# A change to a kernel

A Trainium2 kernel in Tile. Each change is traced through the code before it is run; then its result is given, and at the end why.

## The inputs

From the reference program:

~~~python
D_MODEL = 1024
BATCH = 1
SEQ = 1024
DEPTH = 1
CHUNK = 64
P_DIM = 256
SB_HEAD_DIM = 64
SB_WIDTH = 3 * D_MODEL // 8
SB_HEADS = SB_WIDTH // SB_HEAD_DIM
SB_QBLOCK = 128
ML_HEADS = 4
ML_WIDTH = 3 * D_MODEL // 8
ML_HEAD_DIM = ML_WIDTH // ML_HEADS
CONV_K = 4
SGU_WIDTH = D_MODEL - SB_WIDTH - ML_WIDTH
SGU_GROUPS = 4
SGU_GROUP_DIM = SGU_WIDTH // SGU_GROUPS
SGU_BLOCK = 128
IN_SPLITS = (SB_WIDTH, SB_WIDTH, SB_WIDTH, ML_WIDTH, ML_WIDTH, ML_WIDTH, ML_WIDTH, ML_HEADS, ML_HEADS, SGU_WIDTH, SGU_WIDTH)
N_IN = 3 * SB_WIDTH + 4 * ML_WIDTH + 2 * ML_HEADS + 2 * SGU_WIDTH
N_GROUPS = 4
EXPERTS_PER_GROUP = 8
N_EXPERTS = N_GROUPS * EXPERTS_PER_GROUP
TOP_K = 2
D_EXPERT = D_MODEL // 4
MOE_BLOCK = 512
EPS = 1e-6
kernel_name = "hymba_style_sb_mlstm_gmlp_hmoe_ple"
F32 = jnp.float32
~~~

The reference program's inputs, by name, type and shape:

~~~text
x: float32 [1, 1024, 1024]
p: float32 [1, 1, 1024, 256]
norm1_g: float32 [1, 1024]
w_in: float32 [1, 1024, 3208]
conv_w: float32 [1, 4, 768]
conv_b: float32 [1, 768]
igate_b: float32 [1, 4]
fgate_b: float32 [1, 4]
mnorm_g: float32 [1, 384]
sb_out_g: float32 [1, 384]
sgu_ln_g: float32 [1, 256]
sgu_ln_b: float32 [1, 256]
sgu_w: float32 [1, 4, 128, 128]
sgu_b: float32 [1, 4, 128]
sgu_out_g: float32 [1, 256]
w_out: float32 [1, 1024, 1024]
norm2_g: float32 [1, 1024]
router_gw: float32 [1, 1024, 4]
router_gb: float32 [1, 4]
router_ew: float32 [1, 1024, 32]
router_eb: float32 [1, 32]
w_gate: float32 [1, 32, 1024, 256]
w_up: float32 [1, 32, 1024, 256]
w_down: float32 [1, 32, 256, 1024]
ple_norm_g: float32 [1, 1024]
ple_gate_w: float32 [1, 1024, 1024]
ple_proj_w: float32 [1, 256, 1024]
final_g: float32 [1024]
~~~

## The kernel

This version passes the check below. Parts that the changes do not touch are left out, as marked.

~~~python
import math
from contextlib import ExitStack
import concourse.bass as bass
import concourse.tile as tile
from concourse import mybir
from concourse.bass import ds
from concourse.masks import make_identity
from concourse._compat import with_exitstack
F32 = mybir.dt.float32
F16 = mybir.dt.float16
I32 = mybir.dt.int32
AF = mybir.ActivationFunctionType
OP = mybir.AluOpType
# ... lines 14 to 16 left out
P = 128
S = 1024
D = 1024
NT = S // P
KT = D // P
EPS = 1e-6
SW = 64.0
ISW = 1.0 / SW
# ... lines 25 to 27 left out
HM = 4
# ... lines 29 to 31 left out
NG = 4
# ... lines 33 to 35 left out
NE = 32
EPG = 8
DE = 256
CAP = 128
BIG = 1 << 20
# ... lines 41 to 81 stand in the diff
def hybrid_kernel(ctx, tc, x, p, norm1_g, w_in, conv_w, conv_b, igate_b, fgate_b, mnorm_g, sb_out_g,
                  sgu_ln_g, sgu_ln_b, sgu_w, sgu_b, sgu_out_g, w_out, norm2_g,
                  router_gw, router_gb, router_ew, router_eb, w_gate, w_up, w_down,
                  ple_norm_g, ple_gate_w, ple_proj_w, final_g, out, dbg=None, stop=99):
    nc = tc.nc
    dbg = dbg or {}
    def pool(c, name, bufs=1, side="left", space=None):
        kw = {"space": space} if space is not None else {"side": side, "reuse_waits": "tile"}
        return c.enter_context(tc.tile_pool(name=name, bufs=bufs, **kw))
    const = pool(ctx, "const")
    dram = pool(ctx, "dram", space=DRAM)
    ps = pool(ctx, "ps", 1, space=PSUM)
    small = pool(ctx, "small", 4)
    jk = const.tile([P, D], F16, name="jk")
    turn = {}
    def bank(which, name, dt=F32, n=512):
        i = turn.get(which, 0)
        turn[which] = i + 1
        b = which[i % len(which)]
        return ps.tile([P, n], dt, tag="b" + b, name=name)
# ... lines 102 to 104 left out
    def rows(src, n):
        return bass.AP(tensor=src.tensor, offset=src.offset, ap=[[0, P], [1, n]])
    def rsq(ms, n, cnt, name, tag):
        a = small.tile([P, n], F32, name=name + "a", tag=tag + "a")
        nc.vector.tensor_scalar(a, ms, 1.0 / cnt, EPS, op0=OP.mult, op1=OP.add)
        r = small.tile([P, n], F32, name=name + "r", tag=tag + "r")
        nc.gpsimd.tensor_tensor(r, a, nhalf[:, :n], op=OP.pow)
        return r
    def rnorm(src, n, name, tag):
        ms = small.tile([P, 1], F32, name=name, tag=tag + "m")
        nc.scalar.activation(jk[:, :n], src, AF.Square, accum_out=ms)
        return rsq(ms, 1, n, name, tag)
    def split(hi, lo, src, scale):
        nc.scalar.activation(hi, src, AF.Copy, scale=scale)
        nc.vector.scalar_tensor_tensor(lo, src, scale, hi, op0=OP.mult, op1=OP.subtract)
    def mm3(o, a, w, first, last):
        nc.tensor.matmul(o, a[0], w[0], start=first, stop=False)
        nc.tensor.matmul(o, a[0], w[1], start=False, stop=False)
        nc.tensor.matmul(o, a[1], w[0], start=False, stop=last)
    nc.scalar.preload_act_table_set("natural_log_exp_and_others")
    nhalf = const.tile([P, 8], F32, name="nhalf")
    nc.vector.memset(nhalf, -0.5)
    ident = const.tile([P, P], F32, name="ident")
    make_identity(nc, ident)
    identh = const.tile([P, P], F16, name="identh")
    nc.vector.tensor_copy(identh, ident)
    negm = const.tile([P, P], F16, name="negm")
# ... lines 132 to 138 stand in the diff
    tri = const.tile([P, P], F16, name="tri")
    nc.vector.memset(tri, 1.0)
    nc.gpsimd.affine_select(tri, tri, pattern=[[1, P]], compare_op=OP.is_gt, fill=0.0,
                            base=0, channel_multiplier=-1)
    ones = const.tile([P, P], F16, name="ones")
# ... lines 144 to 150 stand in the diff
    zqk = dram.tile([2 * WM, S], F32, name="zqk")
    zvb = dram.tile([S, HM * (DM + 1)], F32, name="zvb")
    zob = dram.tile([S, WM], F32, name="zob")
    zyc = dram.tile([S, WU], F32, name="zyc")
    mxd = dram.tile([NT * HM, P], F32, name="mxd")
    dcd = dram.tile([NT * HM, 1], F32, name="dcd")
    hn2s = dram.tile([S, 2 * D], F16, name="hn2s")
    h2s = dram.tile([S, D], F32, name="h2s")
    perm = dram.tile([S, 4], I32, name="perm")
    tab = dram.tile([S * NE, 4], I32, name="tab")
    ys = dram.tile([2 * S, D], F32, name="ys")
# ... lines 162 to 175 left out
        def tile(self, shape, dt, tag, name=None, bufs=None):
            offs = self.tags[tag]
            self.n[tag] += 1
            return view(offs[(self.n[tag] - 1) % len(offs)], shape, dt)
# ... lines 180 to 184 left out
    def awake(n, which="7"):
        pz = bank(which, f"awake{n}")
        for _ in range(n):
            nc.tensor.matmul(pz[:, :P], tri, ones, start=True, stop=True)
    def load_w(name, cols, tag="wst"):
# ... lines 190 to 192 left out
        parts = []
        def fetch():
            k0 = 2 * len(parts)
            if k0 == KT:
                return
            st = wp.tile([P, 2, NB], F32, tag)
# ... lines 199 to 204 left out
        for _ in wp.tags[tag]:
            fetch()
        return wh, wl, parts, fetch
    def split_w(W):
        def lo(h, l, st):
            nc.vector.scalar_tensor_tensor(l, st, SW, h, op0=OP.mult, op1=OP.subtract)
            W[3]()
        for n in range(KT // 2):
            if n:
                lo(*W[2][n - 1])
            h, l, st = W[2][n]
# ... lines 216 to 229 left out
    def projN(name, W, n, t, halves=True):
# ... lines 231 to 276 left out
    with ExitStack() as cx:
        xp = pool(cx, "xp", 3, "right")
        g1 = xp.tile([P, D], F32, name="g1", bufs=1)
        vrow = xp.tile([64, P], F32, name="vrow", bufs=1)
        nc.vector.memset(vrow, 0.0)
        xs, rs = {}, {}
        def load(t):
            xs[t] = xp.tile([P, D], F32, name=f"x{t}", tag="x")
            nc.sync.dma_start(xs[t], x[0, t * P:(t + 1) * P, :])
        def root(t):
            rs[t] = rnorm(xs[t], D, f"r1_{t}", "n1")
        def norm(t):
            nc.vector.scalar_tensor_tensor(xs[t], xs[t], rs[t], g1, op0=OP.mult, op1=OP.mult)
        def turned(t):
            sl = slice(t * P, t * P + P)
            pts = []
            for k0 in (0, 4):
                pt = bank("56", f"pt{t}{k0}")
                for k in range(4):
                    nc.tensor.transpose(pt[:, k * P:(k + 1) * P], xs[t][:, (k0 + k) * P:(k0 + k + 1) * P], ident)
                pts.append((k0, pt.rearrange("p (k t) -> p k t", t=P)))
            for k0, pt in pts:
                split(hTh[:, k0:k0 + 4, sl], hTl[:, k0:k0 + 4, sl], pt, 1.0)
        def values(t):
            *_, pz = projN(f"pv{t}", WV, WA, t)
            return pz
        def values_out(t, pz):
            split(V[:, t, :, 0, :], V[:, t, :, 1, :], pz[:, :WA].rearrange("p (h d) -> p h d", d=DA), ISW)
        loads = [(vrow[16:40], conv_w[0].rearrange("j (k c) -> (j k) c", c=P)),
                 (vrow[40:46], conv_b[0].rearrange("(k c) -> k c", c=P)), (vrow[46:50], sgu_b[0]),
                 (gy[:, 0:WA], rows(sb_out_g, WA)), (gy[:, WA:WA + WM], rows(mnorm_g, WM)),
                 (gy[:, WA + WM:], rows(sgu_out_g, WU)),
                 (lgb[:, 0], rows(sgu_ln_g, WU)), (lgb[:, 1], rows(sgu_ln_b, WU))]
        def others_turned():
            pv = bank("56", "pvec")
            nc.tensor.transpose(pv[:, :64], vrow, ident[:64, :64])
            nc.vector.tensor_copy(vec, pv[:, :64])
            pt = bank("56", "psw")
# ... lines 315 to 317 left out
        sw = xp.tile([P, NG, P], F32, name="sw", bufs=1)
        load(0)
        nc.scalar.dma_start(g1, rows(norm1_g, D))
        with tc.manual_schedule(engines=FOUR):
# ... lines 322 to 334 left out
            for t in range(NT):
# ... lines 336 to 338 left out
                if t + 1 < NT:
                    turned(t + 1)
                if t + 2 < NT:
                    norm(t + 2)
                values_out(t, pz)
                if t + 3 < NT:
                    load(t + 3)
# ... lines 346 to 351 stand in the diff
                    nc.gpsimd.dma_start(sw, sgu_w[0].rearrange("g t s -> t g s"))
                    nc.vector.memset(sw[0:64, :, 64:128], 0.0)
                    for _ in sp:
                        pass
                if t == 6:
                    others_turned()
                if t % 4 == 3:
                    for mms, then in proj_qk(0, W0, QKS[0], t // 4):
                        *_, pz = mms
# ... lines 361 to 374 left out
    def sgu(i):
        u, vt = uv[:, i, 0], uv[:, i, 1].rearrange("p (g d) -> p g d", g=NG)
        st = u2.tile([P, NG, 6], F32, name=f"st{i}", tag="st")
# ... lines 378 to 433 left out
        nc.scalar.activation(zr, zr, AF.Exp, scale=-1.0)
# ... lines 435 to 474 left out
        nc.scalar.activation(sg, sg, AF.Exp, scale=-1.0)
# ... lines 476 to 483 left out
    def gate_rows():
        R = NT * HM
# ... lines 486 to 494 left out
        pt = bank("012", "grt")
# ... lines 496 to 510 left out
        pt = bank("012", "gre")
# ... lines 512 to 514 left out
        be = mi[:, HM + R:2 * R + HM]
# ... lines 516 to 520 left out
        pt = bank("012", "grm")
# ... lines 522 to 532 left out
        nc.scalar.activation(e3, m0, AF.Exp, scale=-1.0, bias=gb[:, 2:3])
        yield
        pt = bank("012", "grc")
# ... lines 536 to 540 left out
    def w_out_all():
        def fetch(k):
            st = wp.tile([P, D], F32, "wo")
            nc.sync.dma_start(st, w_out[0, k * P:(k + 1) * P, :])
            return st
# ... lines 546 to 551 left out
    class Step:
        def __init__(self, h, i):
            self.h, self.i, self.n = h, i, (i + 1) * P
        def scores(self):
# ... lines 556 to 559 left out
            for s0 in range(0, n, 512):
# ... lines 561 to 563 left out
                last = s0 + m == n
# ... lines 565 to 584 left out
        def turned(self):
            h, i = self.h, self.i
            self.t = []
            for s0 in range(0, i + 1, 4):
                m = min(4, i + 1 - s0)
                pt = bank("56", f"at{h}{i}{s0}")
                for b in range(m):
                    nc.tensor.transpose(pt[:, b * P:(b + 1) * P], self.zc[:, (s0 + b) * P:(s0 + b + 1) * P], ident)
                self.t.append((m, pt))
# ... lines 594 to 616 left out
        def norm(self):
            i = self.i
            r = rnorm(ya[:, i], WA, f"ra{i}", "na")
            yield
            nc.vector.scalar_tensor_tensor(ya[:, i], ya[:, i], r, gy[:, 0:WA], op0=OP.mult, op1=OP.mult)
            tap("y", lambda d: d[i * P:(i + 1) * P, 0:WA], ya[:, i])
    bc = lambda a, n: a.unsqueeze(2).to_broadcast([P, HM, n])
    v97 = lambda a: a[:, :HM * 97].rearrange("p (h d) -> p h d", d=97)
    class Rows:
        def __init__(self, c):
            self.c, self.sl, self.early, self.po = c, slice(c * P, c * P + P), c < 2, {}
        def tile(self, shape, tag, bufs=1):
            if self.early:
                return wp.tile(shape, F32, tag)
            return m3.tile(shape, F32, name=f"{tag}{self.c}", tag=tag, bufs=bufs)
        def bank(self, which, name):
            return bank("012" if self.early else which, name)
# ... lines 634 to 644 left out
        def load_y(self):
            self.yc = self.tile([P, WU], "ycl", 2)
            nc.sync.dma_start(self.yc, zyc[self.sl, :])
# ... lines 648 to 744 left out
        def out_mm(self, nh, j0=0, j1=KT):
# ... lines 746 to 769 left out
            self.hl = o2.tile([P, 2, D], F16, name=f"hl{t}", tag="hl")
# ... lines 771 to 777 left out
        def hidden(self):
            t = self.c
            self.hT = o2.tile([P, 2, KT, P], F16, name=f"h2T{t}", tag="h2T", bufs=1)
            for a in range(2):
                pt = bank("67", f"h2t{t}{a}", F16, 1024)
                for k in range(KT):
                    nc.tensor.transpose(pt[:, k * P:(k + 1) * P], self.hl[:, a, k * P:(k + 1) * P], identh)
                (nc.vector.tensor_copy if a and t < NT - 1 else nc.scalar.copy)(self.hT[:, a], pt.rearrange("p (k t) -> p k t", t=P))
# ... lines 786 to 844 left out
        def slots(self, which="4"):
# ... lines 846 to 858 left out
            slot = sm(NE, "slot")
# ... lines 860 to 866 left out
        def placed(self, which="4"):
            self.slots(which)
            self.send()
        def send(self):
# ... lines 871 to 874 left out
            for k in range(2):
                nc.gpsimd.tensor_copy(si[:, k:k + 1], sf[:, k:k + 1])
                s_ = nc.gpsimd.indirect_dma_start(
# ... lines 878 to 882 left out
    def projections():
# ... lines 884 to 891 left out
        W = load_w(*jobs[0][:2])
        for _ in split_w(W):
# ... lines 894 to 909 left out
        for n, job in enumerate(jobs):
# ... lines 911 to 915 left out
            W = nxt
    KMAP = (0, 1, 2, 6, 3, 4, 5, 7)
    T = [Rows(c) for c in range(NT)]
    with tc.manual_schedule(engines=FOUR):
# ... lines 920 to 922 left out
        done = 0
# ... lines 924 to 984 left out
    lo = pool(cO, "lo", 1, "right")
# ... lines 986 to 1005 left out
    def clear(a):
        nc.sync.dma_start(ys.rearrange("(a q) (b n) -> a q b n", q=P, b=2)[a], zero.unsqueeze(1).to_broadcast([P, 2, 512]))
    wi = lo.tile([P, 4], F32, name="wi")
    nc.gpsimd.iota(wi, pattern=[[-1, 4]], base=4, channel_multiplier=0, allow_small_or_imprecise_dtypes=True)
    ei = lo.tile([P, NE], F32, name="ei")
    nc.gpsimd.iota(ei, pattern=[[1, NE]], base=0, channel_multiplier=0, allow_small_or_imprecise_dtypes=True)
    vals = const.tile([P, NT, 2, 4], I32, name="vals")
# ... lines 1013 to 1020 stand in the diff
    seen = lo.tile([P, 2], F32, name="seen")
    nc.vector.memset(seen, 0.0)
    tok = lo.tile([P, NT], F16, name="tok")
    nc.gpsimd.iota(tok, pattern=[[P, NT]], base=0, channel_multiplier=1, allow_small_or_imprecise_dtypes=True)
    head = const.tile([P, 2], I32, name="head")
    Macc = const.tile([P, NE], F16, name="Macc")
# ... lines 1027 to 1029 left out
    ysc = []
    class Expert:
        def __init__(self, e, w, g, wx=None, tb=None, xg=None):
            self.e, self.w, self.g, self.wx, self.tb, self.xg = e, w, g, wx, tb, xg
            self.st, self.slot, self.xT = [None] * 3, [None] * 3, None
            self.ids = head[:, e:e + 1] if e in (0, 1) else None
        def fetch(self, slot, a, q=nc.sync):
            self.slot[a] = slot
# ... lines 1038 to 1044 stand in the diff
                self.gw = [self.g.tile([P, KT, 2 * DE], F16, name=f"g{p_}{self.e}", tag=f"g{p_}") for p_ in "hl"]
            cs = slice(a * DE, (a + 1) * DE)
            ks = slice(0, KT) if half is None else slice(half * 4, half * 4 + 4)
# ... lines 1048 to 1056 stand in the diff
                self.dw = [self.wx.tile([P, 2, D], F16, name=f"d{p_}{self.e}", tag=f"d{p_}", bufs=NDW) for p_ in "hl"]
            split(self.dw[0], self.dw[1], self.st[2], SW)
            self.free(2)
        def gather(self):
            if self.ids is None:
                self.ids = self.tb[:, 0:1]
            nc.gpsimd.indirect_dma_start(
                out=self.xg.rearrange("p a k n -> p (a k n)"), out_offset=None, in_=hn2s,
                in_offset=bass.IndirectOffsetOnAxis(ap=self.ids, axis=0),
                bounds_check=S - 1, oob_is_err=False)
        def room(self):
            return self.wx.tile([P, 2, KT, P], F16, name=f"xT{self.e}", tag="xT", bufs=1)
        def turned(self):
            self.xT = self.xT or self.room()
            for a in range(2):
                pt = bank("01", f"xt{self.e}{a}", F16, 1024)
                for k in range(KT):
                    nc.tensor.transpose(pt[:, k * P:(k + 1) * P], self.xg[:, a, k], identh)
                (nc.vector.tensor_copy if a else nc.scalar.copy)(self.xT[:, a], pt.rearrange("p (k t) -> p k t", t=P))
        def up(self, a=None):
            if not a:
                self.pg = bank("23", f"pg{self.e}")
            cs = slice(0, 2 * DE) if a is None else slice(a * DE, a * DE + DE)
            for k in range(KT):
# ... lines 1081 to 1095 stand in the diff
            for nh in range(2):
                ns = slice(nh * 512, nh * 512 + 512)
                pd = bank("56", f"pd{self.e}{nh}")
                for k in range(2):
                    mm3(pd, (self.hT[:, 0, k], self.hT[:, 1, k]), (self.dw[0][:, k, ns], self.dw[1][:, k, ns]),
                        k == 0, k == 1)
                self.pd.append(pd)
        def scaled(self):
            self.yo = self.wx.tile([P, D], F32, name=f"yo{self.e}", tag="yo", bufs=1 if self.e == "o" else NYO)
            for nh, pd in enumerate(self.pd):
                nc.scalar.activation(self.yo[:, nh * 512:nh * 512 + 512], pd, AF.Copy, scale=self.tb.bitcast(F32)[:, 2:3])
        def scatter(self):
            s_ = nc.gpsimd.indirect_dma_start(
                out=ys, out_offset=bass.IndirectOffsetOnAxis(ap=self.tb[:, 1:2], axis=0),
                in_=self.yo, in_offset=None, bounds_check=2 * S - 1, oob_is_err=False)
            if self.e != "o":
                for o in ysc:
# ... lines 1113 to 1127 stand in the diff
        def __init__(self):
# ... lines 1129 to 1150 stand in the diff
            e, a = parts.pop(0)
            E[e].fetch(ready.pop(0), a, q)
    feed(len(ready))
    def at_(c, f, *a):
        if 0 <= c < NT:
            getattr(T[c], f)(*a)
    with tc.manual_schedule(engines=FOUR):
        T[0].turned()
# ... lines 1159 to 1214 left out
        T[n].hidden()
# ... lines 1216 to 1219 left out
        T[n].slots("0")
        last = bank("2", "last")[:, 0:2]
        T[n].count(last)
        nc.vector.tensor_tensor(head, seen, last, op=OP.add)
# ... lines 1224 to 1230 stand in the diff
            spare.append(pool(ctx, "ws4").tile([P, 2 * D], F32, name="ws4"))
        ws2 = pool(ctx, "ws2", 1, "right")
# ... lines 1233 to 1247 stand in the diff
            for t in range(NT):
                nc.tensor.matmul(pcn[:, NE:], ones, LE[:, t], start=(t == 0), stop=(t == NT - 1))
            nc.vector.tensor_copy(cnt[:, 0], pcn[0:1, :NE])
            nc.vector.scalar_tensor_tensor(cnt[:, 1], pcn[0:1, NE:], float(-S), cnt[:, 1], op0=OP.mult, op1=OP.add)
            nc.vector.tensor_reduce(mxc, cnt, axis=AX.XY, op=OP.max)
            nc.vector.tensor_copy(mxi, mxc)
            nc.vector.tensor_copy(cnti, cnt[:, 0])
            nc.vector.tensor_copy(done[:, 1:], pcn[:, NE:])
            nc.gpsimd.dma_start(tabs, tab[0:P * NE].rearrange("(q e) c -> q e c", e=NE))
# ... lines 1257 to 1269 stand in the diff
            T[t].weights()
            T[t].send()
        counts()
    def at_e(e, f, *a):
        if 0 <= e < NE:
            getattr(E[e], f)(*a)
# ... lines 1276 to 1283 stand in the diff
            with tc.For_i(0, NE) as e:
                with tc.For_i(0, S // CAP) as b:
                    n_e = nc.values_load(cnti[:, ds(e, 1)], min_val=0, max_val=S)
                    n_b = nc.values_load(least[:, ds(b, 1)], min_val=0, max_val=S)
# ... lines 1288 to 1298 stand in the diff
    def refill(e):
        while retired[0] < KEEP(e) and ready:
            retired[0] += 1
            kept.append(ready.pop(0))
        feed(min(len(ready), len(parts)))
    retired = [0]
# ... lines 1305 to 1311 stand in the diff
        nc.vector.tensor_tensor(R.own[:, :, 1:], LE[:, :, 1:], LE[:, :, :-1], op=OP.subtract)
        nc.gpsimd.memset(R.acc[:, 0], 0.0)
        for t in range(1, NT):
            nc.gpsimd.tensor_tensor(R.acc[:, t], R.acc[:, t - 1], R.own[:, t - 1], op=OP.add)
    def ranked():
        pk = bank("7", "rank")[:, :NT * NE]
        nc.tensor.matmul(pk, tri, R.own.rearrange("p t e -> p (t e)"), start=True, stop=False)
        nc.tensor.matmul(pk, ones, R.acc.rearrange("p t e -> p (t e)"), start=False, stop=True)
        w = R.s[:, D:D + NT * NE].rearrange("p (t e) -> p t e", e=NE)
        nc.vector.tensor_tensor(w, pk.rearrange("p (t e) -> p t e", e=NE),
                                done[:, :NE].unsqueeze(1).to_broadcast([P, NT, NE]), op=OP.add)
        nc.vector.tensor_tensor(w, w, R.own, op=OP.mult)
# ... lines 1324 to 1478 stand in the diff
        'ple_norm_g', 'ple_gate_w', 'ple_proj_w', 'final_g']
_OUTS = [((1, 1024, 1024), 'float32')]
def kernel(**inputs):
# ... lines 1482 to 1488 left out
    for name in _INS:
        a = _np.ascontiguousarray(inputs[name])
        arrays[f"in_{name}_dram"] = a
        args.append(nc.dram_tensor(f"in_{name}_dram", a.shape, _mybir.dt.from_np(a.dtype), kind="ExternalInput").ap())
    for i, (shape, dtype) in enumerate(_OUTS):
        dt = _mybir.dt.from_np(_np.dtype(dtype))
        args.append(nc.dram_tensor(f"out_{i}_dram", shape, dt, kind="ExternalOutput").ap())
# ... lines 1496 to 1500 left out
~~~

## The check

Each version is built for the chip and then run in the instruction-level simulator with its race detector on. The run must end, and the outputs must be finite and agree with the reference within bounds. A version can fail by a data race, a semaphore race, a deadlock, NaN or inf, wrong values, a read of memory that it has not written, or a refusal by the build. The simulator fills memory that was never written with NaN and refuses most reads of bytes that still belong to an earlier tile. Tile gives a tile its slot at its first write; tiles of one tag take their slots in the order in which the code first writes them, while other ready work may be reordered; a deadlock over slots is found when the kernel is built.

## Change 1, to the kernel above

~~~diff
--- before.py
+++ after.py
@@ -41,41 +41,40 @@
 ZCLAMP = 40.0
 NB = WM + 8
 DEBUG=0
-NWS2 = 4
+NWS2 = 5
 NWS3 = 4
-EARLY = 7
+EARLY = 8
 NX = 3
-SEQ = 31
+HS = 16.0
+CUT = 320
 NDW = 2
 NYO = 2
-GW = {7: (0, 1), 8: (2, 3), 9: (4,)}
+GW = {6: (0,), 7: (1,), 8: (2,), 9: (3,), 10: (4,)}
 GLAG = 1
-RANK = 4
+TAIL = 4
+RANK = 2
 SETS = (9, 30)
-TILES = ((11, 13), (14, 16), (17, 19), (21, 23), (25, 27))
-AFTER = (9, 12, 14, 19, 23, 28, 30)
+TILES = ((10, 13), (14, 17), (17, 20), (21, 24), (25, 28))
+AFTER = (8, 12, 14, 19, 23, 28, 30)
 from collections import defaultdict
 _p = defaultdict(list)
 def add(k, *ops): _p[k] += ops
 for t, (L, C) in enumerate(TILES):
     add((L, "turned"), ("load", t))
-    add((L + 1, "hidden"), ("add", t), ("embed", t))
-    add((L + 1, "gate"), ("norm", t))
+    add((L + 1, "late"), ("add", t))
+    add((L + 2, "mid"), ("rms", t))
+    add((L + 2, "late"), ("norm", t))
+    add((L + 2, "mid"), ("embed", t))
     add((C, "up"), ("turned", t))
     for i in range(2):
         add((C + i, "mm"), ("mm", t, i))
+        add((C + i, "emb"), ("emb", t, i))
         add((C + i, "gate"), ("gate", t, i), ("square", t, i))
-    add((C + 2, "up"), ("out", t))
+    add((C + 2, "mid"), ("out", t))
+    add((C + 2, "gate"), ("send", t))
 add((30, "turned"), ("load", 5))
-add((31, "up"), ("embed", 5), ("add", 5))
-add((31, "turned"), ("norm", 5), ("turned", 5), ("mm", 5, 0, "7", "23"))
-add((31, "hidden"), ("load", 6, 1), ("gate", 5, 0), ("square", 5, 0))
-add((NE, 0), ("mm", 5, 1, "4", "23"), ("load", 7, 0, 0), ("embed", 6), ("add", 6), ("norm", 6), ("gate", 5, 1), ("square", 5, 1))
-add((NE, 1), ("turned", 6), ("out", 5), ("mm", 6, 0, "7", "23"), ("embed", 7), ("add", 7), ("gate", 6, 0), ("square", 6, 0), ("norm", 7))
-add((NE, 2), ("mm", 6, 1, "4", "23"), ("turned", 7), ("gate", 6, 1), ("square", 6, 1))
-add((NE, 3), ("mm", 7, 0, "7", "23"), ("out", 6), ("gate", 7, 0), ("square", 7, 0), ("mm", 7, 1, "4", "23"), ("gate", 7, 1), ("square", 7, 1), ("out", 7))
 PLAN = dict(_p)
-KEEP = lambda e: min(8, max(0, e - 2))
+KEEP = lambda e: min(8, max(0, e - 4))
 HALVES = {3: (0,), 4: (1,), 5: (2,), 6: (3,), 7: (4, 5), 8: (6, 7)}
 FOUR = {mybir.EngineType.PE, mybir.EngineType.Activation, mybir.EngineType.DVE, mybir.EngineType.Pool}
 @with_exitstack
@@ -132,7 +131,9 @@
     nc.vector.memset(negm, 0.0)
     nc.gpsimd.affine_select(negm, negm, pattern=[[-1, P]], compare_op=OP.is_gt, fill=-60000.0,
                             base=0, channel_multiplier=1)
-    wmask = const.tile([P, P], F32, name="wmask")
+    wc = const.tile([P, 2 * P], F32, name="wc")
+    COLS = wc[:, P:].rearrange("p (n t h) -> p n t h", n=4, h=HM)
+    wmask = wc[:, :P]
     nc.vector.memset(wmask, 0.0)
     nc.gpsimd.affine_select(wmask, wmask, pattern=[[1, P]], compare_op=OP.is_ge, fill=-1e30,
                             base=0, channel_multiplier=-1)
@@ -144,7 +145,6 @@
     nc.vector.memset(ones, 1.0)
     one1 = const.tile([P, 1], F32, name="one1")
     nc.vector.memset(one1, 1.0)
-    COLS = const.tile([P, 4, NT, HM], F32, name="COLS")
     gv = const.tile([P, 2, 64], F32, name="gv")
     gates = gv[:, 0].rearrange("p (q t h) -> p q t h", q=2, h=HM)
     vec = gv[:, 1]
@@ -346,6 +346,8 @@
                 for _ in range(2 if t == 2 else t < 2):
                     next(sp)
                 if 0 < t < 5:
+                    if t == 1:
+                        nc.gpsimd.dma_start(vrow[50:58], ple_norm_g[0].rearrange("(k c) -> k c", c=P))
                     for o, src in loads[2 * t - 2:2 * t]:
                         nc.gpsimd.dma_start(o, src)
                 if t == 3:
@@ -1013,8 +1015,10 @@
     for k in range(2):
         nc.gpsimd.iota(vals[:, :, k, 0], pattern=[[P, NT]], base=0, channel_multiplier=1)
         nc.gpsimd.iota(vals[:, :, k, 1], pattern=[[2 * P, NT]], base=k, channel_multiplier=2)
-    nc.gpsimd.memset(vals[:, :, :, 3:4], 0)
     vf32 = vals.bitcast(F32)
+    nc.gpsimd.memset(vals[:, :, 1, 3:4], 0)
+    g3 = vf32[:, :, 0, 3]
+    nc.vector.tensor_scalar(g3, vec[:, 50:58], SW, None, op0=OP.mult)
     places = lo.tile([P, P], F16, name="places")
     nc.gpsimd.iota(places, pattern=[[1, P]], base=-S, channel_multiplier=0, allow_small_or_imprecise_dtypes=True)
     marked = lo.tile([P, 2, 2, P], F16, name="marked")
@@ -1038,7 +1042,7 @@
             self.st[a] = slot.rearrange("p (k n) -> p k n", k=KT if a < 2 else 2)
             q.dma_start(self.st[a], self.w[a].rearrange("(k q) n -> q k n", q=P))
         def free(self, a, now=True):
-            if now and self.e != "o":
+            if now:
                 ready.append(self.slot[a])
         def split_g(self, a, half=None):
             if a == 0 and not half:
@@ -1048,9 +1052,8 @@
             split(self.gw[0][:, ks, cs], self.gw[1][:, ks, cs], self.st[a][:, ks], SW)
             self.free(a, half != 0)
         def split_d(self):
-            if self.e == "o":
-                self.dw = [self.g.tile([P, KT, 2 * DE], F16, name=f"d{p_}o", tag=f"g{p_}").rearrange("p k n -> p (k n)")
-                           [:, :2 * D].rearrange("p (k n) -> p k n", k=2) for p_ in "hl"]
+            if hasattr(self, "dw"):
+                pass
             elif self.e == 0:
                 self.dw = [yaf[:, a * D:(a + 1) * D].bitcast(F16).rearrange("p (k n) -> p k n", k=2) for a in range(2)]
             else:
@@ -1081,15 +1084,14 @@
                 mm3(self.pg[:, cs], (self.xT[:, 0, k], self.xT[:, 1, k]), (self.gw[0][:, k, cs], self.gw[1][:, k, cs]),
                     k == 0, k == KT - 1)
         def act(self):
-            sg_ = self.wx.tile([P, DE], F32, name=f"sgl{self.e}", tag="sgl", bufs=1)
-            nc.scalar.activation(sg_, self.pg[:, :DE], AF.Silu, scale=ISW)
-            self.hm = self.wx.tile([P, DE], F32, name=f"hm{self.e}", tag="hm")
-            nc.vector.scalar_tensor_tensor(self.hm, self.pg[:, DE:], ISW, sg_, op0=OP.mult, op1=OP.mult)
+            self.hm = wc
+            nc.scalar.activation(wc, self.pg[:, :DE], AF.Silu, scale=ISW)
+            nc.vector.scalar_tensor_tensor(wc, self.pg[:, DE:], ISW, wc, op0=OP.mult, op1=OP.mult)
         def hidden(self):
-            ph = bank("4", f"ph{self.e}")
+            ph = bank("0", f"ph{self.e}")
             for k in range(2):
                 nc.tensor.transpose(ph[:, k * P:(k + 1) * P], self.hm[:, k * P:(k + 1) * P], ident)
-            self.hT = self.wx.tile([P, 2, 2, P], F16, name=f"hT{self.e}", tag="hT")
+            self.hT = self.wx.tile([P, 2, 2, P], F16, name=f"hT{self.e}", tag="hT", bufs=1)
             split(self.hT[:, 0], self.hT[:, 1], ph[:, :2 * P].rearrange("p (k t) -> p k t", t=P), 1.0)
         def down(self):
             self.pd = []
@@ -1113,15 +1115,31 @@
                     tc.declare_no_dep(s_.ins, o.ins, reason="distinct rows")
                 ysc.append(s_)
         def run(self):
+            def part(src, n):
+                st = self.wx.tile([P, D], F32, name="wst", tag="wst")
+                nc.sync.dma_start(st.rearrange("p (k n) -> p k n", n=n), src.rearrange("(k q) n -> q k n", q=P))
+                w = [self.wx.tile([P, D], F16, name=f"w{p_}o", tag=f"w{p_}") for p_ in "hl"]
+                split(w[0], w[1], st, SW)
+                return [v.rearrange("p (k n) -> p k n", n=n) for v in w]
+            self.gather()
+            self.turned()
+            self.pg = bank("23", "pgo")
             for a in range(2):
-                self.fetch(self.wx.tile([P, 2 * D], F32, name="wst", tag="wst"), a)
-                self.split_g(a)
-            self.gather()
-            for f in (self.turned, self.up, self.act, self.hidden):
-                f()
-            self.fetch(self.wx.tile([P, 2 * D], F32, name="wst", tag="wst"), 2)
-            for f in (self.split_d, self.down, self.scaled, self.scatter):
-                f()
+                o = self.pg[:, a * DE:(a + 1) * DE]
+                for k in range(KT):
+                    if k % 4 == 0:
+                        w = part(self.w[a][k * P:(k + 4) * P, :], DE)
+                    mm3(o, (self.xT[:, 0, k], self.xT[:, 1, k]), (w[0][:, k % 4], w[1][:, k % 4]), k == 0, k == KT - 1)
+            self.act()
+            self.hidden()
+            self.pd = [bank("56", f"pdo{nh}") for nh in range(2)]
+            for k in range(2):
+                w = part(self.w[2][k * P:(k + 1) * P, :], D)
+                for nh in range(2):
+                    ns = slice(nh * 512, nh * 512 + 512)
+                    mm3(self.pd[nh], (self.hT[:, 0, k], self.hT[:, 1, k]), (w[0][:, 0, ns], w[1][:, 0, ns]), k == 0, k == 1)
+            self.scaled()
+            self.scatter()
     E = [Expert(e, (w_gate[0, e], w_up[0, e], w_down[0, e]), gpool) for e in range(NE)]
     yaf = ya.rearrange("p t n -> p (t n)")
     class GateW:
@@ -1129,22 +1147,23 @@
             self.st, self.slot = [None] * 5, [None] * 5
         def fetch(self, slot, a, q=nc.sync):
             self.slot[a] = slot
-            k = KT if a < 4 else 2
-            src = ple_gate_w[0][:, a * DE:(a + 1) * DE] if a < 4 else ple_proj_w[0]
-            self.st[a] = slot.rearrange("p (k n) -> p k n", k=k)
+            src = ple_gate_w[0][a * 2 * P:(a + 1) * 2 * P] if a < 4 else ple_proj_w[0]
+            self.st[a] = slot.rearrange("p (k n) -> p k n", k=2)
             q.dma_start(self.st[a], src.rearrange("(k q) n -> q k n", q=P))
         def split(self, a, hi, lo):
-            split(hi, lo, self.st[a], SW)
+            if a < 4:
+                for k in range(2):
+                    split(hi[:, k], lo[:, k], self.st[a][:, k], g3[:, 2 * a + k:2 * a + k + 1])
+            else:
+                split(hi, lo, self.st[a], SW)
             ready.append(self.slot[a])
     E.append(GateW())
     parts = [(0, 0), (0, 1), (1, 0), (1, 1), (0, 2)]
     for e in range(NE):
-        if e + 2 <= SEQ:
+        if e + 2 < NE:
             parts += [(e + 2, 0), (e + 2, 1)]
         if e:
             parts += [(e, 2)]
-        if SEQ <= e < NE - 1:
-            parts += [(e + 1, 0), (e + 1, 1)]
         parts += [(NE, a) for a in GW.get(e, ())]
     def feed(n, q=nc.sync):
         for _ in range(n):
@@ -1224,7 +1243,7 @@
         cO.close()
         cM.close()
         cR.close()
-        fg, g3 = yaf[:, 0:D], yaf[:, D:2 * D]
+        fg = yaf[:, 0:D]
         ws3 = pool(ctx, "ws3")
         kept, spare = [], [ws3.tile([P, 2 * D], F32, name=f"ws3{i}") for i in range(3)]
         if NWS3 > 3:
@@ -1233,15 +1252,11 @@
         xgp = pool(ctx, "xgp", 1, "right")
         tabs = xgp.tile([P, NE, 4], I32, name="tabs")
         cnt = xgp.tile([1, 2, NE], F32, name="cnt")
-        mxi = xgp.tile([1, 1], I32, name="mxi")
+        most = xgp.tile([1, 2], I32, name="most")
+        mxi, mxc = most[:, 0:1], most.bitcast(F32)[:, 1:2]
         cnti = xgp.tile([1, NE], I32, name="cnti")
-        mxc = xgp.tile([1, 1], F32, name="mxc")
         done = xgp.tile([P, NE + 1], F32, name="done")
         order = xgp.tile([P, NT, 4], I32, name="order")
-        nc.gpsimd.memset(cnt, 0.0)
-        nc.gpsimd.memset(done[:, 0:1], 0.0)
-        for t in range(NT - 1):
-            nc.gpsimd.memset(cnt[:, 1, AFTER[t]:AFTER[t] + 1], float(S * P * (t + 1)))
         def counts():
             pcn = bank("2", "pcn")[:, :2 * NE]
             nc.tensor.matmul(pcn[:, :NE], ones, Macc, start=True, stop=True)
@@ -1257,13 +1272,17 @@
         xgs = [xgp.tile([P, 2, KT, P], F16, name=f"xg{i}") for i in range(NX - 1)]
         xgs.append(yaf[:, 2 * D:].bitcast(F16).rearrange("p (a k n) -> p a k n", a=2, k=KT))
         assert NX == 3
-        spare[3:3] = [ws2.tile([P, 2 * D], F32, name=f"ws2{i}") for i in range(NWS2)]
+        spare[3:3] = [ws2.tile([P, 2 * D], F32, name=f"ws2{i}") for i in range(NWS2)][::-1]
         ready[0:0] = spare[:EARLY]
         feed(EARLY)
         for e in range(2):
             E[e].xg = xgs[e]
         E[0].gather()
         E[1].gather()
+        nc.gpsimd.memset(cnt, 0.0)
+        nc.gpsimd.memset(done[:, 0:1], 0.0)
+        for t in range(NT - 1):
+            nc.gpsimd.memset(cnt[:, 1, AFTER[t]:AFTER[t] + 1], float(S * P * (t + 1)))
         ready[0:0] = spare[EARLY:]
         feed(len(spare) - EARLY, nc.gpsimd)
         for t in (n - 2, n - 1, n):
@@ -1276,8 +1295,11 @@
     over = nc.values_load(mxi, min_val=0, max_val=S * S)
     with tc.If(over > CAP):
         with tc.tile_pool(name="ovc", bufs=1, side="right") as ovc:
+            xo = ovc.tile([P, 2, KT, P], F16, name="xTo")
             late = ovc.tile([1, 1], F32, name="late")
             nc.vector.tensor_reduce(late, cnt[:, 1], axis=AX.X, op=OP.max)
+            lateh = ovc.tile([1, 1], F16, name="lateh")
+            nc.vector.tensor_scalar(lateh, late, 0.0, 2.0 * S, op0=OP.is_gt, op1=OP.mult)
             least = ovc.tile([1, S // CAP], I32, name="least")
             nc.gpsimd.iota(least, pattern=[[CAP, S // CAP]], base=0, channel_multiplier=0)
             nc.vector.tensor_scalar(least[:, 0:1], late, 0.0, float(S), op0=OP.is_le, op1=OP.mult)
@@ -1288,11 +1310,16 @@
                     with tc.If(n_e > n_b):
                         sq = lambda w: w[0, ds(e, 1)].rearrange("o k n -> (o k) n")
                         more = Expert("o", (sq(w_gate), sq(w_up), sq(w_down)), ovc, ovc, None, xgs[-1])
-                        more.xT = more.room()
+                        more.xT = xo
                         more.tb = ovc.tile([P, 4], I32, name="tbo")
                         nc.gpsimd.dma_start(more.tb, tab.rearrange("(b q e) c -> b q e c", q=CAP, e=NE)
                                             [ds(b, 1), :, ds(e, 1), :].rearrange("b q e c -> q (b e c)"))
                         more.run()
+            pl = bank("4", "late")[:, :1]
+            nc.tensor.matmul(pl, ones[0:1, :], lateh, start=True, stop=True)
+            gone = ovc.tile([P, 1], F32, name="gone")
+            nc.vector.tensor_copy(gone, pl)
+            nc.vector.tensor_scalar(tabs[:, :, 1], tabs[:, :, 1], gone, None, op0=OP.add)
     wx = pool(ctx, "wx", 2, "right")
     for e in range(NE):
         E[e].tb, E[e].xg, E[e].wx = tabs[:, e], xgs[e % NX], wx
@@ -1305,7 +1332,7 @@
     def slot():
         return (kept or ready).pop(0)
     def ranks():
-        R.s = slot()
+        R.s = yaf[:, :2 * D]
         f = R.s.bitcast(F16).rearrange("p (a t e) -> p a t e", a=8, e=NE)
         R.own, R.acc = f[:, 0, :NT], f[:, 1, :NT]
         nc.vector.tensor_copy(R.own[:, :, 0:1], LE[:, :, 0:1])
@@ -1324,155 +1351,249 @@
         R.at = R.s[:, D + NT * NE:D + NT * NE + NT]
         nc.vector.tensor_reduce(R.at, w, axis=AX.X, op=OP.add)
         R.pos = R.s.bitcast(I32)[:, 3 * D // 2:3 * D // 2 + NT]
-    def reorder():
-        sent = []
-        for t in range(NT):
+    sent = []
+    def reorder(*ts):
+        for t in ts:
             nc.gpsimd.tensor_copy(R.pos[:, t:t + 1], R.at[:, t:t + 1])
             s_ = nc.gpsimd.indirect_dma_start(
                 out=perm, out_offset=bass.IndirectOffsetOnAxis(ap=R.pos[:, t:t + 1], axis=0), in_=vals[:, t, 0, :], in_offset=None)
             for o in sent:
                 tc.declare_no_dep(s_.ins, o.ins, reason="distinct rows")
             sent.append(s_)
-        kept.append(R.s)
-        nc.gpsimd.dma_start(order, perm.rearrange("(t q) c -> q t c", q=P))
     class R:
         pass
     W = E[NE]
     def gate_w(a):
-        nh, n = a // 2, a % 2
-        if n == 0:
-            pg_.append([slot().bitcast(F16).rearrange("p (k n) -> p k n", k=KT) for _ in "hl"])
-        W.split(a, *(w[:, :, n * DE:(n + 1) * DE] for w in pg_[nh]))
+        if a % 2 == 0:
+            pg_.append([slot().bitcast(F16).rearrange("p (k n) -> p k n", k=4) for _ in "hl"])
+        W.split(a, *(w[:, a % 2 * 2:a % 2 * 2 + 2] for w in pg_[a // 2]))
     def proj_w():
         pw.append(slot().bitcast(F16).rearrange("p (a k n) -> p a k n", a=2, k=2))
         W.split(4, pw[0][:, 0], pw[0][:, 1])
     pg_, pw, sets = [], [], []
     def new_set():
         a, b, c = (slot() for _ in range(3))
-        sets.append(((a[:, :D], a[:, D:]), b, c[:, :D].bitcast(F16).rearrange("p (a k t) -> p a k t", a=2, k=KT), c[:, D:]))
+        sets.append(((a[:, :D], a[:, D:]), b, c[:, :D].bitcast(F16).rearrange("p (a k t) -> p a k t", a=2, k=KT),
+                     c[:, D:D + 512], c[:, D + 512:D + 768], c[:, D + 768:].bitcast(F16).rearrange("p (a k t) -> p a k t", a=2, k=2)))
     outs = []
     class Gate:
         def __init__(self, t):
-            self.t = t
+            self.pgs = {}
+            self.t, self.eng = t, nc.vector if t > NT - TAIL else nc.gpsimd
         def rows(self, out, src):
-            nc.gpsimd.indirect_dma_start(out=out, out_offset=None, in_=src,
+            return nc.gpsimd.indirect_dma_start(out=out, out_offset=None, in_=src,
                                          in_offset=bass.IndirectOffsetOnAxis(ap=order[:, self.t, 0:1], axis=0),
                                          bounds_check=S - 1, oob_is_err=False)
-        def load(self, s=0, n=None):
-            assert len(ysc) > (AFTER + (NE - 1,))[self.t]
-            h, self.y0, self.hT, self.gt = sets[s]
+        def load(self, *a):
+            self.load_h(*a)
+            self.load_y()
+        def load_h(self, s=0, n=None):
+            h, self.y0, self.hT, self.gt, self.pin, self.pT = sets[s]
             self.h3 = h[self.t % 2 if n is None else n]
-            self.pin = wx.tile([P, 2 * P], F32, name=f"pin{self.t}", tag="pin", bufs=1)
             self.rows(self.h3, h2s)
             self.rows(self.pin, p[0, 0])
-            self.rows(self.y0, ys.rearrange("(s k) n -> s (k n)", k=2))
+        def load_y(self):
+            assert len(ysc) > (AFTER + (NE - 1,))[self.t]
+            y_ = self.rows(self.y0, ys.rearrange("(s k) n -> s (k n)", k=2))
+            for e, s_ in enumerate(ysc):
+                if e > (AFTER + (NE,))[self.t]:
+                    tc.declare_no_dep(y_.ins, s_.ins, reason="rows of other tokens, or the same again")
+            seen_by.append((self.t, y_))
         def add(self):
             for a in range(2):
-                nc.vector.tensor_tensor(self.h3, self.h3, self.y0[:, a * D:(a + 1) * D], op=OP.add)
+                self.eng.tensor_tensor(self.h3, self.h3, self.y0[:, a * D:(a + 1) * D], op=OP.add)
+        def rms(self):
             ms = small.tile([P, 1], F32, name=f"ms{self.t}", tag="ms")
             nc.scalar.activation(jk, self.h3, AF.Square, accum_out=ms)
             self.r = rsq(ms, 1, D, f"rg{self.t}", "n3")
         def norm(self):
             self.hn = self.y0[:, :D]
-            nc.vector.scalar_tensor_tensor(self.hn, self.h3, self.r, g3, op0=OP.mult, op1=OP.mult)
-        def embed(self):
-            pt = bank("01", f"ptr{self.t}")[:, :2 * P]
+            self.eng.tensor_scalar(self.hn, self.h3, self.r, None, op0=OP.mult)
+        def embed(self, which="7"):
+            pt = bank(which, f"ptr{self.t}")[:, :2 * P]
             for k in range(2):
                 nc.tensor.transpose(pt[:, k * P:(k + 1) * P], self.pin[:, k * P:(k + 1) * P], ident)
-            self.pT = wx.tile([P, 2, 2, P], F16, name=f"pT{self.t}", tag="pT")
             split(self.pT[:, 0], self.pT[:, 1], pt.rearrange("p (k t) -> p k t", k=2), 1.0)
-        def turned(self):
+        def turned(self, which="74"):
             for k0 in range(0, KT, 4):
-                pt = bank("01", f"h3t{self.t}{k0}")
+                pt = bank(which[k0 // 4], f"h3t{self.t}{k0}")
                 for k in range(4):
                     nc.tensor.transpose(pt[:, k * P:(k + 1) * P], self.hn[:, (k0 + k) * P:(k0 + k + 1) * P], ident)
-                split(self.hT[:, 0, k0:k0 + 4], self.hT[:, 1, k0:k0 + 4], pt.rearrange("p (k t) -> p k t", t=P), 1.0)
-        def mm(self, nh, be="4", bg="7"):
+                split(self.hT[:, 0, k0:k0 + 4], self.hT[:, 1, k0:k0 + 4], pt.rearrange("p (k t) -> p k t", t=P), HS)
+        def mm(self, nh, which="7", cuts=(0, 512)):
+            for a, b in zip(cuts, cuts[1:]):
+                pg = bank(which, f"pgt{self.t}{nh}" + "b" * (a > 0))
+                for k in range(KT):
+                    mm3(pg[:, :b - a], (self.hT[:, 0, k], self.hT[:, 1, k]), [w[:, k % 4, nh * 512 + a:nh * 512 + b] for w in pg_[k // 4]],
+                        k == 0, k == KT - 1)
+                self.pgs[nh, a] = pg
+        def emb(self, nh, which="4"):
             ns = slice(nh * 512, nh * 512 + 512)
-            self.pd = bank(be, f"ppd{self.t}{nh}")
+            self.pd = bank(which, f"ppd{self.t}{nh}")
             for k in range(2):
                 mm3(self.pd, (self.pT[:, 0, k], self.pT[:, 1, k]), (pw[0][:, 0, k, ns], pw[0][:, 1, k, ns]), k == 0, k == 1)
-            self.pg = bank(bg, f"pgt{self.t}{nh}")
-            for k in range(KT):
-                mm3(self.pg, (self.hT[:, 0, k], self.hT[:, 1, k]), (pg_[nh][0][:, k], pg_[nh][1][:, k]), k == 0, k == KT - 1)
-        def gate(self, nh):
-            ns = slice(nh * 512, nh * 512 + 512)
-            nc.scalar.activation(self.gt[:, ns], self.pg, AF.Tanh, scale=0.5 * ISW)
-            nc.vector.scalar_tensor_tensor(self.gt[:, ns], self.gt[:, ns], 1.0, self.pd, op0=OP.add, op1=OP.mult)
-            nc.vector.scalar_tensor_tensor(self.h3[:, ns], self.gt[:, ns], 0.5 * ISW, self.h3[:, ns], op0=OP.mult, op1=OP.add)
-        def square(self, nh):
+        def gate(self, nh, a=0, b=512):
+            cs, ns = slice(a, b), slice(nh * 512 + a, nh * 512 + b)
+            nc.scalar.activation(self.gt[:, cs], self.pgs[nh, a][:, :b - a], AF.Tanh, scale=0.5 * ISW / HS)
+            nc.vector.scalar_tensor_tensor(self.gt[:, cs], self.gt[:, cs], 1.0, self.pd[:, cs], op0=OP.add, op1=OP.mult)
+            nc.vector.scalar_tensor_tensor(self.h3[:, ns], self.gt[:, cs], 0.5 * ISW, self.h3[:, ns], op0=OP.mult, op1=OP.add)
+        def square(self, nh, a=0, b=512):
             if nh == 0:
                 self.sq = small.tile([P, 2], F32, name=f"sq{self.t}", tag="sq")
-            nc.scalar.activation(jk[:, :512], self.h3[:, nh * 512:nh * 512 + 512], AF.Square,
-                                 accum_out=self.sq[:, nh:nh + 1])
+            nc.scalar.activation(jk[:, :b - a], self.h3[:, nh * 512 + a:nh * 512 + b], AF.Square, accum_out=self.sq[:, nh:nh + 1])
+        def summed(self):
+            self.ms = small.tile([P, 1], F32, name=f"ms{self.t}", tag="ms")
+            nc.vector.tensor_scalar(self.ms, self.sq[:, 0:1], 1.0 / D, EPS, op0=OP.mult, op1=OP.add)
+        def more(self):
+            nc.vector.scalar_tensor_tensor(self.ms, self.sq[:, 1:2], 1.0 / D, self.ms, op0=OP.mult, op1=OP.add)
+        def gained(self, a, b, eng=nc.vector):
+            eng.tensor_tensor(self.h3[:, a:b], self.h3[:, a:b], fg[:, a:b], op=OP.mult)
+        def last(self):
+            self.r = small.tile([P, 1], F32, name="rl", tag="n4r")
+            nc.gpsimd.tensor_tensor(self.r, self.ms, nhalf[:, :1], op=OP.pow)
+            nc.vector.tensor_scalar(self.h3[:, 384:], self.h3[:, 384:], self.r, None, op0=OP.mult)
+            nc.scalar.activation(self.h3[:, :384], self.h3[:, :384], AF.Copy, scale=self.r)
+            self.away()
         def out(self):
             nc.vector.tensor_tensor(self.sq[:, 0:1], self.sq[:, 0:1], self.sq[:, 1:2], op=OP.add)
-            r = rsq(self.sq[:, 0:1], 1, D, f"rf{self.t}", "n4")
-            nc.vector.scalar_tensor_tensor(self.h3, self.h3, r, fg, op0=OP.mult, op1=OP.mult)
+            self.r = rsq(self.sq[:, 0:1], 1, D, f"rf{self.t}", "n4")
+        def send(self):
+            if self.eng is nc.vector:
+                nc.vector.scalar_tensor_tensor(self.h3, self.h3, self.r, fg, op0=OP.mult, op1=OP.mult)
+            else:
+                self.eng.tensor_scalar(self.h3, self.h3, self.r, None, op0=OP.mult)
+                self.gained(0, D, self.eng)
+            self.away()
+        def away(self):
             s_ = nc.gpsimd.indirect_dma_start(
                 out=out[0], out_offset=bass.IndirectOffsetOnAxis(ap=order[:, self.t, 0:1], axis=0), in_=self.h3, in_offset=None)
             for o in outs:
                 tc.declare_no_dep(s_.ins, o.ins, reason="distinct rows")
             outs.append(s_)
+    seen_by = []
     G = [Gate(t) for t in range(NT)]
+    def scatter(e):
+        if e >= 0:
+            E[e].scatter()
+            for t, y_ in seen_by:
+                if e > (AFTER + (NE,))[t]:
+                    tc.declare_no_dep(ysc[-1].ins, y_.ins, reason="rows of other tokens, or the same again")
     def plan(e, point):
-        for f, t, *a in PLAN.get((e, point), ()):
+        for f, t, *a in PLAN.pop((e, point), ()):
             getattr(G[t], f)(*a)
     with tc.manual_schedule(engines=FOUR):
         nc.scalar.activation(jk[:, :1], vf32[:, n, 1, 2:3], AF.Silu)
         E[0].turned()
         E[2].gather()
         E[0].split_d()
-        for e in range(NE):
+        for e in range(NE - 1):
             refill(e)
-            if e <= SEQ:
-                at_e(e - 2, "scatter")
+            scatter(e - 2)
             at_e(e + NX, "gather")
             if e == RANK:
                 ranks()
-            if e == RANK + 1:
-                reorder()
+            if RANK < e <= RANK + 4:
+                reorder(2 * (e - RANK - 1), 2 * (e - RANK - 1) + 1)
+            if e == RANK + 6:
+                nc.gpsimd.dma_start(order, perm.rearrange("(t q) c -> q t c", q=P))
                 nc.gpsimd.dma_start(fg, rows(final_g, D))
-                nc.gpsimd.dma_start(g3, rows(ple_norm_g, D))
             E[e].up()
             plan(e, "up")
-            if e >= SEQ:
-                at_e(e - 1, "down")
-                E[e].split_d()
             E[e].act()
-            if e >= SEQ:
-                at_e(e - 1, "scaled")
-                at_e(e - 1, "scatter")
-            at_e(e + 1, "turned")
+            E[e + 1].turned()
+            if e == NE - 2:
+                E[e + 1].dw = [w.rearrange("p (k n) -> p k n", k=2) for w in slot().bitcast(F16).rearrange("p (a n) -> a p n", a=2)]
+                E[e + 1].split_d()
             plan(e, "turned")
-            E[e].hidden()
-            plan(e, "hidden")
+            plan(e, "mm")
+            at_e(e - 1, "down")
             if e == RANK:
                 ranked()
-            if e + 2 <= SEQ:
+            if e + 2 < NE:
                 E[e + 2].split_g(0)
+            plan(e, "mid")
+            if e + 2 < NE:
                 E[e + 2].split_g(1)
-            elif e < NE - 1:
-                E[e + 1].split_g(0)
-                E[e + 1].split_g(1)
-            if e < SEQ:
-                plan(e, "mm")
-                at_e(e - 1, "down")
-                if e:
-                    E[e].split_d()
-                for a in GW.get(e - GLAG, ()):
-                    gate_w(a) if a < 4 else proj_w()
-                if e in SETS:
-                    new_set()
-                plan(e, "gate")
-                at_e(e - 1, "scaled")
+            plan(e, "late")
+            E[e].hidden()
+            plan(e, "emb")
+            if e:
+                E[e].split_d()
+            for a in GW.get(e - GLAG, ()):
+                gate_w(a) if a < 4 else proj_w()
+            if e in SETS:
+                new_set()
+            at_e(e - 1, "scaled")
+            plan(e, "gate")
             plan(e, "end")
-        plan(NE, "pre")
-        E[NE - 1].down()
-        E[NE - 1].scaled()
-        E[NE - 1].scatter()
-        for n in range(20):
-            plan(NE, n)
+        a, z = NE - 2, NE - 1
+        scatter(a - 1)
+        G[6].load_h(1)
+        E[z].up()
+        E[z].act()
+        G[5].embed("7")
+        E[a].down()
+        E[a].scaled()
+        scatter(a)
+        G[5].add()
+        E[z].hidden()
+        G[5].rms()
+        G[5].norm()
+        G[7].load_h(0, 0)
+        E[z].down()
+        E[z].scaled()
+        G[6].load_y()
+        scatter(z)
+        G[5].turned("01")
+        G[7].load_y()
+        G[5].mm(0, "23")
+        G[5].emb(0, "7")
+        G[5].gate(0)
+        G[5].square(0)
+        G[6].embed("0")
+        G[6].add()
+        G[6].rms()
+        G[6].norm()
+        G[5].mm(1, "23")
+        G[5].emb(1, "4")
+        G[6].turned("01")
+        G[5].gate(1)
+        G[5].square(1)
+        G[6].mm(0, "23")
+        G[6].emb(0, "7")
+        G[5].out()
+        G[5].send()
+        G[6].gate(0)
+        G[6].square(0)
+        G[7].embed("0")
+        G[7].add()
+        G[7].rms()
+        G[7].norm()
+        G[6].mm(1, "23")
+        G[6].emb(1, "4")
+        G[7].turned("01")
+        G[6].gate(1)
+        G[6].square(1)
+        G[7].emb(0, "7")
+        G[7].mm(0, "23")
+        G[6].out()
+        G[6].send()
+        G[7].gate(0)
+        G[7].square(0)
+        G[7].emb(1, "4")
+        G[7].summed()
+        G[7].gained(0, 512)
+        G[7].mm(1, "23", (0, CUT, 512))
+        G[7].gate(1, 0, CUT)
+        G[7].square(1, 0, CUT)
+        G[7].more()
+        G[7].gained(512, 512 + CUT)
+        G[7].gate(1, CUT, 512)
+        G[7].square(1, CUT, 512)
+        G[7].gained(512 + CUT, D)
+        G[7].more()
+        G[7].last()
+    assert not PLAN, PLAN
 _INS = ['x', 'p', 'norm1_g', 'w_in', 'conv_w', 'conv_b', 'igate_b', 'fgate_b', 'mnorm_g', 'sb_out_g',
         'sgu_ln_g', 'sgu_ln_b', 'sgu_w', 'sgu_b', 'sgu_out_g', 'w_out', 'norm2_g',
         'router_gw', 'router_gb', 'router_ew', 'router_eb', 'w_gate', 'w_up', 'w_down',
~~~

### Trace

1. Hunks in order.
 - Constants: NWS2 5, EARLY 8, new GW, TILES, AFTER, RANK 2, KEEP(e)=e-4. SEQ is removed and the plan points are renamed.
 - `wc` [P,256] F32 holds `wmask` and COLS.
 - `vrow[50:58]` takes ple_norm_g. `g3` moves into `vals[..., 0, 3]`.
 - `free`, `split_d`, `act` (in `wc`), `hidden` (bank 0, hT bufs=1).
 - `run` streams weights through 4 KiB `wst`.
 - GateW is cut by rows. The parts list is simplified.
 - `mxi`/`mxc` share `most`. Memsets move later. The ws2 list is reversed.
 - Overflow block: `xo`, `lateh`, bank 4 `late`, and `tabs[:, :, 1]` is raised.
 - `R.s` becomes yaf[0:2D]. `reorder` is spread over iterations.
 - Sets carry pin and pT. Gate methods, scatter no-deps, a new loop and a new tail.

2. Plan points. The loop runs e=0..30 and calls up, turned, mm, mid, late, emb, gate, end. The keys are L turned, L+1 late, L+2 mid/late, C up, C and C+1 mm/emb/gate, and C+2 mid/gate. The largest are C+2=30 and (30,"turned"). All are popped, so `assert not PLAN` holds for one build.

3. `assert len(ysc) > AFTER[t]`. At iteration e, `scatter(e - 2)` makes the length e-1.
 - t=0: e=10, 9>8. t=1: e=14, 13>12. t=2: e=17, 16>14. t=3: e=21, 20>19. t=4: e=25, 24>23. t=5: e=30, 29>28.
 - Tail: scatter(29), scatter(30), then G6 has 31>30. After scatter(31), G7 has 32>31. All hold.

4. Does anything still need `wmask` or COLS when `act` overwrites `wc`? The printed uses precede the expert phase and the unseen ones belong to the mLSTM. COLS is 4·8·4=128 columns, which fits `wc[:, P:]`. Inside the loop, `E[e].hidden()` reads wc before the next `act`, and Tile orders the overlap.

5. g3. `vrow` is zeroed, rows 50..57 are loaded at t=1, and `others_turned` transposes at t=6. `vec[:, 50:58]` is therefore written before `tensor_scalar(g3, ...)`. The memset now covers only k=1 of word 3, and g3 fills k=0, so no word of vals stays unwritten. The perm rows carry these bits, but only `order[:, t, 0:1]` is used.

6. Scaling. Weights are ·64·g and hT is ·16 (`HS`). The Tanh scale is 0.5/(64·16), and `norm` drops g. These agree. Row split: part a holds rows 256a..256a+255, stored at k = a%2*2 of `pg_[a//2]`. `mm` reads `k % 4` of `pg_[k // 4]`. Same mapping.

7. PSUM in the loop. Bank 7 is held by mm from (C,"mm") to (C,"gate"), and again at C+1. Could `embed` take bank 7 in between? Embeds fall at 12,16,19,23,27. The mm iterations are 13,14,17,18,20,21,24,25,28,29. Disjoint. Bank 4 runs from emb to gate in one iteration. Bank 0: `E[e+1].turned` copies out before `E[e].hidden`.

8. PSUM in the tail. G5 mm(0) takes one of 2/3 and is gated before mm(1). G6.turned uses 0 and 1, both already read. G6.mm(0) takes the same one of 2/3 again, after G5.gate(0) and G5.gate(1). For G7.mm(1) the cuts take both 2 and 3, after G7.gate(0) read mm(0). Each reader is coded before the next writer of its bank, so no slot cycle shows. `self.pd` is replaced only after gate(0).

9. Set reuse. G1 loads y0 and pin at 14, after G0 embed (12) and turned (13). G2 loads at (17,"turned"), after G1.turned at (17,"up"). G5 takes h[1], G3 having been sent at 26. G7 takes set 0 h[0], G4 having been sent at 30, and its pin load follows G5.embed. G7.load_y follows G5.turned. The set's sub-slices are 1024+512+256+256=2048 F32. Fine.

10. yaf. E[0].dw lies in yaf[0:2D] and `E[0].down` runs at e=1. `ranks` writes at e=2. own and acc end at column 384, w is 1024..1279, at 1280..1287, pos 1536..1543. Reorder runs at e=3..6 on tiles 0..7. fg is loaded at e=8 over 0..1023. The order DMA is also at e=8, and its first use is at 10. Closed.

11. Slots. The spares number 9, with 8 fed early and 1 later. Demand: 2 at e=7, 2+3 at e=9, 1 at e=11, then 1+3 at e=30. KEEP(9)=5 against a demand of 7, so `new_set` takes two straight from ready. Is ready empty there? E[11]'s two gates, E[9]'s down and W's part were just freed, so it is not. Steady state takes 10 slots out of circulation. At least 3 must still circulate, and 4 at e=11. The initial `ready` count is in left-out lines, so this cannot be totalled.

12. Tail weight. `E[31].dw` uses one slot as two [P,2048] F16 halves. The bytes fit, and `hasattr(self, "dw")` passes it through. Whether iterating that view is accepted depends on the builder. (31,2) is fed at refill(30).

13. Expert buffers. hT has bufs=1. down(e-1) is coded before hidden(e), and in the tail E[30].down comes before E[31].hidden. yo alternates two slots with scatter(e-2) issued before scaled(e-1). dw(e) reuses dw(e-2), which was consumed at e-1.

14. Overflow `run`. Columns 0:256 and 256:512 of one bank form two accumulation groups, one after the other. The second start clears written-bits over the bank. The Trainium skill's PSUM page says only bits are cleared, not data, and the first group is already complete. The two pd groups use separate banks.

15. No-deps between y loads and later scatters. For t=2, scatter 15 is unordered with the load. Tile t's tokens have their last expert at or below AFTER[t]. Otherwise `cnt[:, 1]` is positive, `over > CAP`, and every block runs in the overflow loop. Could the regular scatters then rewrite rows being read? `lateh` is 2048, exact in F16, and K=1 matmul spreads it to `gone`. `tabs[:, :, 1]` then passes 2S-1 and the bounds check drops the writes. The dependencies on scatters ≤ AFTER[t] remain. Rows are disjoint in one case and nothing is written in the other.

16. Engines. Pool runs add, norm and gain for t≤4 on SBUF operands only. The gates that read PSUM stay on DVE and ACT. G7: summed, `more` after square(1,0,320), then again after square(1,320,512). sq[:,1] is overwritten after its read, so the sum is whole. Each `gained` follows the square of its columns.

17. Space. ws2 adds 8192 B. wx loses sgl 1024, hm 2048, hT 1024, pin 1024 and pT 2048, which is 7168. Net about +1 KiB against that peak. The total cannot be formed from the printed lines.

18. Weighing. No fault follows from a printed line. What stays open is the hidden slot count, the 1 KiB growth and the iterated view. The riskiest new access is the y gather unordered with later scatters. It is closed by the AFTER test and by `tensor_scalar(tabs[:, :, 1], ..., gone, ...)`. The forecast is a pass.

Verdict before the run: it passes the check (chance of passing: 77 in 100).

### Result

The version passed the check.

## Why change 1 passed

A near version read memory that it had not written, or went out of bounds:

~~~text
RuntimeError: Attempt to read data for sbuf tensor wol_118 (id: 19) accessed memory that's uninitialized
~~~

From that version to this one:

~~~diff
--- before.py
+++ after.py
@@ -305,5 +305,4 @@
         loads = [(vrow[16:40], conv_w[0].rearrange("j (k c) -> (j k) c", c=P)),
                  (vrow[40:46], conv_b[0].rearrange("(k c) -> k c", c=P)), (vrow[46:50], sgu_b[0]),
-                 (vrow[50:58], ple_norm_g[0].rearrange("(k c) -> k c", c=P)),
                  (gy[:, 0:WA], rows(sb_out_g, WA)), (gy[:, WA:WA + WM], rows(mnorm_g, WM)),
                  (gy[:, WA + WM:], rows(sgu_out_g, WU)),
@@ -348,4 +347,6 @@
                     next(sp)
                 if 0 < t < 5:
+                    if t == 1:
+                        nc.gpsimd.dma_start(vrow[50:58], ple_norm_g[0].rearrange("(k c) -> k c", c=P))
                     for o, src in loads[2 * t - 2:2 * t]:
                         nc.gpsimd.dma_start(o, src)
~~~

The new gain vector needed a DMA into `vrow`, and the easiest place to put it was `loads`. That list is issued in pairs: `if 0 < t < 5` with `loads[2 * t - 2:2 * t]` covers indices 0 to 7, which is eight entries. The printed list has exactly eight, ending in `(lgb[:, 1], rows(sgu_ln_b, WU))`. The change keeps it at eight and issues `vrow[50:58]` separately under `if t == 1`, before the transpose of `vrow` at t = 6.

The near version put the `ple_norm_g` entry fourth in `loads`, making nine. The last slice stops at index 8, so the pair `(lgb[:, 1], ...)` was pushed out and never issued. Its bytes stayed unwritten.

The message names `wol_118`, not `lgb`. Likely `lgb` is a view inside that tensor; the allocation lines are not printed. The two versions differ only in this placement, which pins the cause. The rule comes from the code, the slice bounds against the list length, and the message shows the unwritten read.

The trace in hindsight. The forecast was right. Step 15 closed the riskiest ordering. Step 5 proved that rows 50 to 57 of `vrow` are loaded, but did not recount `loads` against four slices of two, so the near fault's place went unchecked. Step 11 left the initial `ready` count open, and step 12's "fed at refill(30)" is a guess that hangs on it. Step 4 rested partly on left-out uses, and step 17 could form no total. The pass settles for the build and simulator the slot supply, the added 1 KiB or so and the iterated view; the chip was not run.

To carry over. When a load is added to a list that a loop issues in fixed slices, multiply trips by slice width and compare with the list's length. An entry inserted in the middle silently drops the last one.
